# A change to a kernel

A Trainium2 kernel in raw Bass. Each change is traced through the code before it is run; then its result is given, and at the end why.

## The inputs

From the reference program:

~~~python
D_MODEL = 1024
BATCH = 1
SEQ = 1024
DEPTH = 1
PLE_DIM = 256
D_MIX = D_MODEL
GDN_HEADS = 4
GDN_DK = 128
GDN_DV = 128
GDN_QK_W = GDN_HEADS * GDN_DK
GDN_V_W = GDN_HEADS * GDN_DV
GDN_CONV = 4
GDN_CHUNK = 64
CONF_CH = D_MIX - GDN_V_W
CONF_WIDTH = 31
N_GROUPS = 8
EXPERTS_PER_GROUP = 8
N_EXPERTS = N_GROUPS * EXPERTS_PER_GROUP
TOP_K = 2
D_EXPERT = 256
MOE_BLOCK = 128
EPS = 1e-6
IN_COLS = 2 * GDN_QK_W + 2 * GDN_V_W + 2 * GDN_HEADS + 2 * CONF_CH
kernel_name = 'hybrid_gdn_conformer_hmoe_block'
_drawn_inputs = setup_inputs
def setup_inputs(seed: int = 0) -> dict:
    key = jax.random.key(seed)
    ks = jax.random.split(key, 24)
    f32 = jnp.float32
    def nrm(k, shape, scale):
        return jax.random.normal(k, shape, f32) * scale
    def gain(k, shape):
        return 1.0 + 0.05 * jax.random.normal(k, shape, f32)
    dt = jnp.exp(jax.random.uniform(ks[5], (DEPTH, GDN_HEADS), f32, np.log(1e-3), np.log(1e-1)))
    return {
        'x': nrm(ks[0], (BATCH, SEQ, D_MODEL), 1.0),
        'p': nrm(ks[1], (DEPTH, BATCH, SEQ, PLE_DIM), 1.0),
        'g_mix': gain(ks[2], (DEPTH, D_MODEL)),
        'w_in': nrm(ks[3], (DEPTH, D_MODEL, IN_COLS), D_MODEL ** -0.5),
        'w_conv_qkv': nrm(ks[4], (DEPTH, GDN_CONV, 2 * GDN_QK_W + GDN_V_W), GDN_CONV ** -0.5),
        'a_log': jnp.log(jax.random.uniform(ks[6], (DEPTH, GDN_HEADS), f32, 1.0, 16.0)),
        'dt_bias': dt + jnp.log(-jnp.expm1(-dt)),
        'g_gdn_out': gain(ks[7], (DEPTH, GDN_DV)),
        'b_glu': nrm(ks[8], (DEPTH, 2 * CONF_CH), 0.02),
        'w_conv_dw': nrm(ks[9], (DEPTH, CONF_WIDTH, CONF_CH), CONF_WIDTH ** -0.5),
        'b_conv_dw': nrm(ks[10], (DEPTH, CONF_CH), 0.02),
        'ln_conv_g': gain(ks[11], (DEPTH, CONF_CH)),
        'ln_conv_b': nrm(ks[12], (DEPTH, CONF_CH), 0.02),
        'w_out': nrm(ks[13], (DEPTH, D_MIX, D_MODEL), D_MIX ** -0.5),
        'g_moe': gain(ks[14], (DEPTH, D_MODEL)),
        'w_group_router': nrm(ks[15], (DEPTH, D_MODEL, N_GROUPS), D_MODEL ** -0.5),
        'w_expert_router': nrm(ks[16], (DEPTH, D_MODEL, N_EXPERTS), D_MODEL ** -0.5),
        'w_up': nrm(ks[17], (DEPTH, N_EXPERTS, D_MODEL, 2 * D_EXPERT), D_MODEL ** -0.5),
        'w_down': nrm(ks[18], (DEPTH, N_EXPERTS, D_EXPERT, D_MODEL), D_EXPERT ** -0.5),
        'g_ple': gain(ks[19], (DEPTH, D_MODEL)),
        'w_ple_gate': nrm(ks[20], (DEPTH, D_MODEL, D_MODEL), D_MODEL ** -0.5),
        'w_ple_proj': nrm(ks[21], (DEPTH, PLE_DIM, D_MODEL), PLE_DIM ** -0.5),
        'g_final': gain(ks[22], (D_MODEL,)),
    }
def setup_inputs(seed=0):
    import zlib
    import numpy as np
    out = dict(_drawn_inputs(seed))
    spreads = {}
    factors = {'b_glu': 3.714, 'ln_conv_b': 4.496, 'g_ple': 6.908}
    for name, (base, spread) in spreads.items():
        noise = np.random.default_rng([zlib.crc32(name.encode()), seed]).standard_normal(out[name].shape)
        drawn = base * np.exp(spread * noise) if base else spread * noise
        out[name] = __import__('jax').numpy.asarray(drawn.astype(out[name].dtype))
    for name, factor in factors.items():
        out[name] = (out[name] * factor).astype(out[name].dtype)
    return out
~~~

## The kernel

This version passes the check below. Parts that the changes do not touch are left out, as marked.

~~~python
from contextlib import ExitStack
import concourse.bass as bass
from concourse import mybir
P = 128
F32 = mybir.dt.float32
F32R = mybir.dt.float32r
F16 = mybir.dt.float16
BF16 = mybir.dt.bfloat16
I32 = mybir.dt.int32
ALU = mybir.AluOpType
ACT = mybir.ActivationFunctionType
AX = mybir.AxisListType
ds = bass.ds
# ... lines 14 to 18 left out
    def __init__(self, sem, names, credit=False):
        self.sem, self.names, self.next = sem, list(names), 0
# ... lines 21 to 30 left out
def hybrid_block_kernel(nc, x, p, g_mix, w_in, w_conv_qkv, a_log, dt_bias, g_gdn_out, b_glu,
                        w_conv_dw, b_conv_dw, ln_conv_g, ln_conv_b, w_out, g_moe, w_group_router,
                        w_expert_router, w_up, w_down, g_ple, w_ple_gate, w_ple_proj, g_final, out):
    T, D = x.shape[1], x.shape[2]
    NT, NJ = T // P, D // P
    H, DK = a_log.shape[1], g_gdn_out.shape[1]
    QKV = w_conv_qkv.shape[2]
    NQ = QKV // P
# ... lines 39 to 52 left out
    G2 = range(2)
    def sb(name, shape, dt=F32, ctx=None):
        return (ctx or top).enter_context(nc.sbuf_tensor(name, shape, dt))
    def psum(name, shape, dt=F32, ctx=None):
        return (ctx or top).enter_context(nc.psum_tensor(name, shape, dt))
    def sem(name):
        return top.enter_context(nc.semaphore(name))
    s_turn = sem("s_turn")
    def wait_alone(eng, sem_, value):
        eng.wait_ge(sem_, value)
        eng.sem_inc(s_turn, 1)
    def mm3(ps, lhs, rhs, first, last):
        for k, (a, b) in enumerate(((0, 0), (0, 1), (1, 0))):
            ins = nc.tensor.matmul(ps, lhs[a], rhs[b], start=first and k == 0, stop=last and k == 2)
        return ins
    with top:
        ident = sb("ident", [P, P])
# ... lines 70 to 73 left out
        qkvT = sb("qkvT", [P, NQ, T], ctx=proj)
# ... lines 75 to 87 left out
        def at_right(name, shape, dt=F32):
# ... lines 89 to 92 left out
        HF = [slice(0, 512), slice(512, 1024)]
# ... lines 94 to 102 left out
        def for_taps(name, shape, dt=F32):
# ... lines 104 to 125 left out
        kind = [n[0] for n in order]
# ... lines 127 to 150 left out
        with ExitStack() as c1:
# ... lines 152 to 186 left out
            def _(act):
# ... lines 188 to 212 left out
                def drain(b):
                    i, ps = num[b], ps_b[bank(b)]
                    if kind[b] == "u":
                        return
                    for h in G2:
# ... lines 218 to 224 left out
                        elif kind[b] == "z":
                            nc.scalar.activation(zT[:, i, HF[h]], ps[:, h, :], ACT.Copy).then_inc(a_drain, 1)
                        else:
# ... lines 228 to 232 left out
                            nc.scalar.activation(cin[c][:, KQ - 1 + 512 * h:KQ - 1 + 512 * (h + 1)], ps[:, h, :],
                                                 ACT.Copy).then_inc(a_drain, 1)
                def decay_inputs():
                    act.wait_ge(*p_steps.sem_at("ba"))
                    nc.scalar.activation(ba[:], ps_ba[:, :, 2 * H:4 * H], ACT.Copy).then_inc(*a_steps("ba"))
# ... lines 238 to 270 left out
                nc.scalar.activation(wba[:, :, 0:2 * H], wbraw[:], ACT.Copy).then_inc(*a_steps("ba_hi"))
# ... lines 272 to 282 left out
            def _(pool):
                done = 0
                def alone(ins):
# ... lines 286 to 288 left out
                    pool.wait_ge(g_mask, done)
# ... lines 290 to 298 left out
                for t in range(NT):
                    pool.wait_ge(a_sq, t + 1)
                    nc.gpsimd.tensor_scalar(ss[:, t:t + 1], ss[:, t:t + 1], 1.0 / D, EPS, ALU.mult, ALU.add).then_inc(*g_steps(f"ms{t}"))
# ... lines 302 to 320 left out
                for t in range(NT):
                    if t >= 2:
                        pool.wait_ge(*p_steps.sem_at(f"E{t - 2}"))
                    nc.gpsimd.tensor_tensor(GT[t % 2], sm["g"][:, t, :].unsqueeze(2).to_broadcast(F4),
                                            tri[:].unsqueeze(1).to_broadcast(F4), ALU.mult).then_inc(*g_steps(f"GT{t}"))
            @blk.vector
            def _(dve):
# ... lines 328 to 339 left out
                def low(t):
                    dve.wait_ge(a_hi, t + 1)
                    nc.vector.tensor_tensor(n1[1][:, :, t * P:(t + 1) * P], ps_x[t % 2],
                                            n1[0][:, :, t * P:(t + 1) * P].bitcast(F32), ALU.subtract).then_inc(v_lo, 1)
                def w_low(b):
                    dve.wait_ge(a_wh, b + 1)
                    nc.vector.tensor_tensor(wl[wslot(b)], wraw[b % 2][:], wh[wslot(b)].bitcast(F32),
                                            ALU.subtract).then_inc(v_low, 1)
# ... lines 348 to 368 left out
                nc.vector.tensor_tensor(wba[:, :, 2 * H:4 * H], wbraw[:], wba[:, :, 0:2 * H].bitcast(F32), ALU.subtract).then_inc(*v_steps("ba_lo"))
                dve.wait_ge(*a_steps.sem_at("vecs"))
                dve.wait_ge(*v_steps.sem_at("pad"))
                def gated(i, h):
# ... lines 373 to 375 left out
                    nc.vector.scalar_tensor_tensor(upad[:, KC - 1 + 512 * h:KC - 1 + 512 * (h + 1)], ps_b[bank(b)][:, h, :],
                                                   BGLU(i), gate[:, HF[h]], ALU.add, ALU.mult).then_inc(v_u, 1)
# ... lines 378 to 408 left out
                def softplus_inputs():
# ... lines 410 to 413 left out
                    nc.vector.tensor_tensor(sm["y"][:], ba[:, :, H:2 * H], dtb[:].unsqueeze(1).to_broadcast(hb), ALU.add).then_inc(*v_steps("y"))
# ... lines 415 to 426 left out
                    dve.wait_ge(*v_steps.sem_at("sp"))
# ... lines 428 to 513 left out
            def _(pe):
# ... lines 515 to 517 left out
                nc.tensor.transpose(ps_v[:, 1, 0:RV], vrow[0:RV, 1, :], ident[0:RV, 0:RV]).then_inc(*p_steps("vecs"))
# ... lines 519 to 531 left out
                def part(b, h, js):
                    w, ps = wslot(b), ps_b[bank(b)]
# ... lines 534 to 621 left out
        v_one = Steps(sem("dve_one"), ["ms", "rc", "bk"] + both("vb") + ["eq"] + both("c8", "cr") + ["ee"] + both("qk", "lt") + ["ec"] + elim)
# ... lines 623 to 629 left out
        with ExitStack() as c4:
# ... lines 631 to 674 left out
            def _(act):
# ... lines 676 to 684 left out
                def keys(i):
                    for g in G2:
# ... lines 687 to 689 left out
                        nc.scalar.activation(kt[i % 2][g][:], Bk[g][:], ACT.Copy).then_inc(*a_one(f"kt{g}"))
# ... lines 691 to 700 left out
                def blocks(i):
                    for g in G2:
# ... lines 703 to 705 left out
                        nc.scalar.activation(Y[g][:], A[g][0][:], ACT.Copy).then_inc(*a_one(f"y8{g}"))
                def kept(i, l):
                    for g in G2:
# ... lines 709 to 715 left out
                        else:
                            nc.scalar.activation(U[g][CK[1], :, CK[0]], A[g][0][CK[1], :, CK[1]], ACT.Copy).then_inc(*a_two(f"U{l}{g}"))
                def corner(i):
                    for g in G2:
                        act.wait_ge(*p_two.sem_at(f"Y6{g}", i))
                        nc.scalar.activation(Y[g][CK[0], :, CK[1]], A[g][1][CK[0], :, CK[0]], ACT.Copy, scale=-1.0).then_inc(*a_two(f"Y6{g}"))
# ... lines 722 to 733 left out
                def solved(i, g):
# ... lines 735 to 739 left out
                    nc.scalar.activation(va[:], Bk[1][:], ACT.Copy).then_inc(*a_two(f"va{g}"))
# ... lines 741 to 785 left out
            def _(pool):
                def scaled(i):
# ... lines 788 to 790 left out
                    for g in G2:
                        tab = dti[:, rows(i, g), :]
                        nc.gpsimd.tensor_tensor(tab, tab, brk[:, tile_of(i, g), :].unsqueeze(2).to_broadcast(F4), ALU.mult).then_inc(*g_one(f"dt{g}"))
                    for g in G2:
# ... lines 795 to 799 left out
                        nc.gpsimd.tensor_tensor(d8[g][:], dti[:, rows(i, g), :], blk8[:].unsqueeze(1).to_broadcast(F4), ALU.mult).then_inc(*g_one(f"d8{g}"))
                def level(i, l, g, to, done):
                    nc.gpsimd.tensor_tensor(to[:], LT[g][:], lev[:, l - 3:l - 2, :].to_broadcast(F4), ALU.mult).then_inc(*done)
# ... lines 803 to 829 left out
                def decayed(i, g):
# ... lines 831 to 833 left out
                    nc.gpsimd.tensor_tensor(Sg[:], S[g][:], gtc[:, rows(i, g)].unsqueeze(2).to_broadcast(F4), ALU.mult).then_inc(*g_two(f"Sg{g}"))
# ... lines 835 to 884 left out
            def _(dve):
# ... lines 886 to 906 left out
                def corners(i):
                    for g in G2:
                        dve.wait_ge(*p_one.sem_at(f"KK{g}", i))
                        dve.wait_ge(*g_one.sem_at(f"d8{g}", i))
                        nc.vector.tensor_tensor(d8[g][:], Bk[2 + g][:], d8[g][:], ALU.mult).then_inc(*v_one(f"c8{g}"))
                    for g in G2:
                        dve.wait_ge(*v_one.sem_at(f"c8{g}", i))
# ... lines 914 to 932 left out
                def start_blocks(i):
# ... lines 934 to 936 left out
                    nc.vector.tensor_copy(X8[:], dl8[:].unsqueeze(1).to_broadcast([P, 2 * H, BS])).then_inc(*v_one("ec"))
                def eliminate(i, columns):
                    for m in columns:
# ... lines 940 to 944 left out
                        nc.vector.tensor_tensor(X8[:, :, 0:m], X8[:, :, 0:m], tmp8[:, :, 0:m], ALU.subtract).then_inc(*v_one(f"ex{m}"))
# ... lines 946 to 969 left out
                def remainder(i, g):
# ... lines 971 to 975 left out
                    nc.vector.tensor_tensor(R[:], vb[i % 2][g][:], Bk[0][:], ALU.subtract).then_inc(*v_two(f"R{g}"))
# ... lines 977 to 1047 left out
            def _(pe):
# ... lines 1049 to 1059 left out
                def turn(i, c, g):
# ... lines 1061 to 1070 left out
                    heads(lambda h: nc.tensor.transpose(bank[:, h], qkvs[g][:, H * n + h], ident[:])).then_inc(*p_one(f"t{c}{g}"))
# ... lines 1072 to 1083 left out
                def blocks(i):
                    for g in G2:
# ... lines 1086 to 1088 left out
                        heads(lambda h: nc.tensor.transpose(A[g][0][:, h], X[g][:, h], ident[:])).then_inc(*p_one(f"Y8{g}"))
# ... lines 1090 to 1155 left out
                def turn_out(i, g):
# ... lines 1157 to 1161 left out
                    heads(lambda h: nc.tensor.transpose(Bk[g][:, h], on[g][:, h], ident[:])).then_inc(*p_two(f"ty{g}"))
# ... lines 1163 to 1271 left out
        def early(t, n):
            return isinstance(t, int) and t < n
        def tile(t):
            return hres[:, ds(t, 1), :] if not isinstance(t, int) else hres[:, t:t + 1, :]
        o_mh, o_ml, o_o0, o_o1, o_h0, o_h1, o_sq, o_ms, o_rs = (sem("out_" + n) for n in ("mh", "ml", "o0", "o1", "h0", "h1", "sq", "ms", "rs"))
        o_xn, o_T, o_xT, o_r, o_lg = (sem("out_" + n) for n in ("xn", "T", "xT", "r", "lg"))
        s_wo_hi, s_wo_lo = sem("s_wo_hi"), sem("s_wo_lo")
        s_wr, s_wrp, s_gb = sem("s_wr"), sem("s_wrp"), sem("s_gb")
        s_xr = [sem(f"s_xr{g}") for g in G2]
# ... lines 1281 to 1286 stand in the diff
            xr = [sb(f"xr{g}", [P, D], ctx=c5) for g in G2]
            xn2 = [sb(f"xn2{g}", [P, D], ctx=c5) for g in G2]
            xT = sb("xT", [P, NJ, P], ctx=c5)
            gB = sb("gB", [P, D], ctx=c5)
            wr = sb("wr", [P, NJ, NRP], ctx=c5)
            junk5 = sb("junk5", [P, D], BF16, c5)
            s1 = [sb(f"s1{g}", [P, 1], ctx=c5) for g in G2]
            r1 = [sb(f"r1{g}", [P, 1], ctx=c5) for g in G2]
            ps_o = psum("ps_o", [P, 2, 512], ctx=c5)
            ps_T = psum("ps_T", [P, NJ, P], ctx=c5)
            ps_r = psum("ps_r", [P, 512], ctx=c5)
            blk = c5.enter_context(nc.Block())
            @blk.sync
            def _(sp):
                for j in range(NWO, NJ):
                    sp.wait_ge(s_wo_lo, j - NWO + 1)
# ... lines 1303 to 1308 stand in the diff
                    else:
                        wait_alone(sp, o_h1, t + 1)
                        sp.dma_start(xr[g][:], x[0, ds((t + 2) * P, P), :]).then_inc(s_xr[g], 16)
                        wait_alone(sp, o_xn, t + 1)
                    sp.dma_start(xn_rows[ds(t * P, P), :], xn2[g][:]).then_inc(s_xn[g], 16)
# ... lines 1314 to 1317 left out
            def _(act):
# ... lines 1319 to 1322 left out
                def mix_high(t, g):
# ... lines 1324 to 1327 left out
                    nc.scalar.activation(mix[g][0][:, H:NJ, :], convT[:, :, tok], ACT.Copy).then_inc(o_mh, 1)
                def channels(t):
# ... lines 1330 to 1333 left out
                    nc.scalar.activation(xT[:, 4:8, :], ps_T[:, 4:8, :], ACT.Copy).then_inc(o_xT, 1)
                mix_high(0, 0)
                for j in range(NJ):
                    act.wait_ge(s_wo[j % NWO], 16 * (j // NWO + 2))
                    nc.scalar.activation(wo[0][:, j, :], wo_raw[j % NWO], ACT.Copy).then_inc(s_wo_hi, 1)
                def step(t, g, i, last):
# ... lines 1340 to 1345 left out
                    nc.scalar.activation(junk5[:].unsqueeze(1), tile(t), ACT.Square, scale=float(D) ** -0.5, accum_out=s1[g][:]).then_inc(o_sq, 1)
# ... lines 1347 to 1361 left out
            def _(dve):
                def mix_low(t, g):
# ... lines 1364 to 1366 left out
                    nc.vector.tensor_tensor(mix[g][1][:, H:NJ, :], convT[:, :, tok], mix[g][0][:, H:NJ, :].bitcast(F32),
                                            ALU.subtract).then_inc(o_ml, 1)
                def keep_logits(t):
                    dve.wait_ge(o_r, t + 1)
                    nc.vector.tensor_copy(logits[:, ds(t, 1), :], ps_r[:, 0:NR].unsqueeze(1)).then_inc(o_lg, 1)
                mix_low(0, 0)
                for j in range(NJ):
                    dve.wait_ge(s_wo_hi, j + 1)
                    nc.vector.tensor_tensor(wo[1][:, j, :], wo_raw[j % NWO], wo[0][:, j, :].bitcast(F32), ALU.subtract).then_inc(s_wo_lo, 1)
# ... lines 1376 to 1397 left out
            def _(pe):
# ... lines 1399 to 1405 left out
                def out_both():
                    for j in range(NJ):
                        pe.wait_ge(s_wo_lo, j + 1)
# ... lines 1409 to 1413 left out
                def transposes(t, g):
                    pe.wait_ge(o_xn, t + 1)
                    if not early(t, 1):
                        pe.wait_ge(o_xT, t)
                    for j in range(NJ):
                        last = nc.tensor.transpose(ps_T[:, j, :], xn2[g][:, j * P:(j + 1) * P], ident[:])
                    last.then_inc(o_T, 1)
# ... lines 1421 to 1451 left out
        def at_edge(name, shape, dt=F32):
            return edge.enter_context(nc.sbuf_tensor(name, shape, dt, side="right"))
        xg = [at_edge(f"xg{k}", [P, D]) for k in range(NS)]
        xg_x = at_edge("xg_x", [C, D])
# ... lines 1456 to 1458 left out
        def gather(to, count, index):
            nc.gpsimd.indirect_dma_start(to, None, xn_rows, bass.IndirectOffsetOnAxis(index, 0),
                                         bounds_check=T - 1, oob_is_err=False).then_inc(count, 16)
# ... lines 1462 to 1466 left out
        def fetch_up(sp, k, c, e):
            sp.dma_start(wup[k][c][:], up_p[:, e, :, :]).then_inc(s_up[k], 16)
# ... lines 1469 to 1474 stand in the diff
            i64 = sb("i64", [P, NE], ctx=c6)
            iP = sb("iP", [P, P], ctx=c6)
            iN = sb("iN", [P, NIP], ctx=c6)
            val = sb("val", [P, NT, 2], ctx=c6)
            stri = sb("stri", [P, P], BF16, c6)
            on16 = sb("on16", [P, P], BF16, c6)
            t8 = {n: sb("r8_" + n, W8, ctx=c6) for n in ("gd", "ge", "eq", "ca", "oh", "ing", "d", "e1", "c1", "o1", "d2", "e2", "c2")}
            t1 = {n: sb("r1_" + n, [P, NT, 1], ctx=c6) for n in ("gm", "gs", "gw", "gi", "m1", "i1", "m2", "i2", "ex", "dn", "rc")}
            t2 = {n: sb("r2_" + n, [P, NT, 2], ctx=c6) for n in ("ev", "rank", "m", "slot", "ovk", "pk", "a", "b", "c", "up", "ep", "pair", "mp", "mn")}
            big = sb("r_big", [P, NT, NG, 8], ctx=c6)
            oh = sb("r_oh", [P, NT, 2, NE], BF16, c6)
            ohs = sb("r_ohs", [P, NT, NE], BF16, c6)
            rt = sb("r_rt", [P, NT, NE], ctx=c6)
            w4 = sb("r_w4", [P, NT, 2, NE], ctx=c6)
            nxa, nex, cum, ovs, one64 = (sb("r_" + n, [P, NE], ctx=c6) for n in ("nxa", "nex", "cum", "ovs", "one64"))
            itf = sb("r_itf", [P, 2 * NT, NIP], ctx=c6)
            it16 = sb("r_it16", [P, 2 * NT, NIP], F16, c6)
            sl16 = sb("r_sl16", [P, 2 * NT, P], F16, c6)
# ... lines 1493 to 1501 stand in the diff
            def _(sp):
                for k in range(NS):
# ... lines 1504 to 1508 left out
            def _(dve):
                done = 0
                def then(ins, name=None):
                    nonlocal done
                    done += 1
                    ins.then_inc(s_rv, 1)
                    dve.wait_ge(s_rv, done)
# ... lines 1516 to 1601 left out
            def _(pool):
# ... lines 1603 to 1620 left out
                    nc.gpsimd.tensor_copy(gi[k][:], gidx[:, k:k + 1]).then_inc(s_idx, 1)
                for k in range(NS):
                    pool.wait_ge(s_idx, k + 1)
# ... lines 1624 to 1635 stand in the diff
                for t in range(NT):
                    last = nc.tensor.matmul(ps_tot[:, 0:NE], on16[:], ohs[:, t, :], start=t == 0, stop=t == NT - 1)
                last.then_inc(s_rp, 1)
                earlier = ps_pre[:].rearrange("p t e -> p (t e)")
                nc.tensor.matmul(earlier, stri[:], flat, start=True, stop=False)
# ... lines 1641 to 1653 stand in the diff
        N_X, N_0 = 3, 7
        wring.close()
        wgs = ExitStack()
        def pieces(first_, last_):
# ... lines 1658 to 1690 stand in the diff
            xgT_x = sb("xgT_x", [P, NJ, C], ctx=c7)
            sil_x = sb("sil_x", [C, FE], ctx=c7)
            hb_x = sb("hb_x", [C, FE], ctx=c7)
            hT_x = sb("hT_x", [P, NJF, C], ctx=c7)
            ye_x = qkvT[0:C, NT + 1, :]
# ... lines 1696 to 1700 left out
            ye = [qkvT[:, NT + 2 + k, :] for k in range(NS)]
            ps_x = [psum(f"ps_xg{h}", [P, NJ // 2, P], ctx=c7) for h in G2]
            ps_u = [psum(f"ps_u{k}", [P, 2 * FE], ctx=c7) for k in range(NS)]
            ps_h = psum("ps_hx", [P, NJF, 2 * P], ctx=c7)
# ... lines 1705 to 1716 left out
            def _(sp):
                def fetch_over(v):
                    e = sp.value_load(eov[0:1, ds(v, 1)], min_val=0, max_val=NE - 1)
                    wait_alone(sp, s_od, v + 1)
                    sp.dma_start(wup_x[:], up_p[:, ds(e, 1), :, :]).then_inc(s_oup, 16)
                    sp.dma_start(wdn_x[:], dn_p[:, ds(e, 1), :, :]).then_inc(s_odn, 16)
                def fetch_pairs(first_, last_):
                    with sp.Fori(first_, last_) as i:
                        for k in range(NS):
# ... lines 1726 to 1730 left out
                            for c in G2:
                                fetch_down(sp, k, c, ds(p + NS + NPR * c, 1))
# ... lines 1733 to 1741 left out
                for j in range(NWJ):
                    if j >= NRAW:
                        sp.wait_ge(s_wg_lo, j - NRAW + 1)
# ... lines 1745 to 1753 stand in the diff
                        sp.dma_start(gF, g_final.unsqueeze(0).partition_broadcast(P)).then_inc(s_gfin, 16)
                for k in range(NS):
                    sp.wait_ge(s_sto[k], 16 * NIT)
# ... lines 1757 to 1762 stand in the diff
                    nc.gpsimd.tensor_copy(gi[k][:], gidx[:, p]).then_inc(s_idx, 1)
                    wait_alone(pool, s_idx, count)
                    gather(xg[k][:], s_gat[k], gi[k][:, 0:1])
                def scatter(k, p, count):
                    nc.gpsimd.tensor_copy(si[k][:], sidx[:, p]).then_inc(s_idx, 1)
                    wait_alone(pool, s_idx, count)
                    nc.gpsimd.indirect_dma_start(y_rows, bass.IndirectOffsetOnAxis(si[k][:, 0:1], 0), ye[k], None,
                                                 bounds_check=2 * T - 1, oob_is_err=False).then_inc(s_sto[k], 16)
                def turn(i, k):
                    p = NS * i + k
                    wait_alone(pool, s_T, p - NS + 1)
                    fetch_tokens(k, ds(p, 1), 2 * p - NS + 1)
# ... lines 1775 to 1777 left out
                def over_tokens(v):
                    nc.gpsimd.tensor_copy(gi_x[:], gidx[0:C, ds(NPR + v, 1)]).then_inc(s_oidx, 1)
# ... lines 1780 to 1786 left out
                with pool.If(n_over > 0):
                    with pool.Fori(0, n_over) as v:
                        nc.gpsimd.tensor_copy(si_x[:], sidx[0:C, ds(NPR + v, 1)]).then_inc(s_oidx, 1)
# ... lines 1790 to 1792 left out
                        nc.gpsimd.indirect_dma_start(y_rows, bass.IndirectOffsetOnAxis(si_x[:, 0:1], 0), ye_x, None,
                                                     bounds_check=2 * T - 1, oob_is_err=False).then_inc(s_osto, 16)
# ... lines 1795 to 1805 left out
            def _(act):
                def tokens(k, p):
                    act.wait_ge(s_T, p + 1)
                    nc.scalar.activation(xgT[k][:, 0:HJ, :], ps_x[0][:], ACT.Copy).then_inc(s_x0, 1)
                def silu(k, p, rows=slice(0, P)):
                    act.wait_ge(s_u, p + 1)
# ... lines 1812 to 1819 stand in the diff
                    silu(k, p)
                    if not last:
                        tokens(1 - k, p + 1)
                    result(k, p, None if isinstance(i, int) and i == 0 else 16 * i)
                def weights_high(j):
                    act.wait_ge(s_wg[j % NRAW], 16 * (j // NRAW + 1))
                    nc.scalar.activation(wg[0][j], wg_raw[j % NRAW], ACT.Copy).then_inc(s_wg_hi, 1)
# ... lines 1827 to 1833 left out
                with act.If(n_over > 0):
                    with act.Fori(0, n_over) as v:
                        act.wait_ge(s_oT, v + 1)
                        nc.scalar.activation(xgT_x[:, 0:HJ, :], ps_x[0][:, :, 0:C], ACT.Copy).then_inc(s_ox0, 1)
# ... lines 1838 to 1840 left out
                        nc.scalar.activation(ye_x[:, HF[0]], ps_y[HC[0], 0, :], ACT.Copy).then_inc(s_oy0, 1)
# ... lines 1842 to 1857 left out
            def _(dve):
# ... lines 1859 to 1866 left out
                def hidden_turned(k, p):
                    dve.wait_ge(s_hT, p + 1)
                    if not first(p, NS):
                        dve.wait_ge(s_d, p - NS + 1)
# ... lines 1871 to 1878 stand in the diff
                    hidden(k, p)
                    if not last:
# ... lines 1881 to 1883 left out
                def weights_low(j):
                    dve.wait_ge(s_wg_hi, j + 1)
                    nc.vector.tensor_tensor(wg[1][j], wg_raw[j % NRAW], wg[0][j].bitcast(F32), ALU.subtract).then_inc(s_wg_lo, 1)
# ... lines 1887 to 1893 left out
                with dve.If(n_over > 0):
                    with dve.Fori(0, n_over) as v:
# ... lines 1896 to 1902 left out
                        nc.vector.tensor_copy(ye_x[:, HF[1]], ps_y[HC[0], 1, :]).then_inc(s_oy1, 1)
# ... lines 1904 to 1921 left out
            def _(pe):
# ... lines 1923 to 2005 left out
                    for k in range(NS):
                        pair(i, k)
# ... lines 2008 to 2015 stand in the diff
        with ExitStack() as c8:
# ... lines 2017 to 2032 stand in the diff
                    if last_pair(t):
                        sp.wait_ge(f_out, t + 1)
# ... lines 2035 to 2042 stand in the diff
                for g in G2:
                    sp.wait_ge(s_fo[g], 16 * NT // 2)
            @blk.scalar
            def _(act):
                def square(t, g, n):
                    nc.scalar.activation(junk8[n][:].unsqueeze(1), tile(t), ACT.Square, scale=float(D) ** -0.5,
                                         accum_out=s8[n][g][:]).then_inc((f_sqa, f_sqb)[n], 1)
                def square_ahead(t, g):
                    if not early(t, 1):
                        act.wait_ge(f_sqa, t)
                    wait_alone(act, f_y2, t + 1)
                    square(t, g, 0)
                def high(t, g):
# ... lines 2056 to 2066 stand in the diff
                def step(t, g, i, last):
                    act.wait_ge(f_g0, t + 1)
                    nc.scalar.activation(hn[g][:, HF[0]], ps_g[:, 0, :], ACT.Sigmoid).then_inc(f_sg0, 1)
                    if not last:
                        high(t + 1, 1 - g)
                    act.wait_ge(f_g1, t + 1)
                    nc.scalar.activation(hn[g][:, HF[1]], ps_g[:, 1, :], ACT.Sigmoid).then_inc(f_sg1, 1)
                    if not early(t, 1):
                        act.wait_ge(f_sqb, t)
                    wait_alone(act, f_h3, t + 1)
# ... lines 2077 to 2096 left out
            def _(dve):
                def add_experts(t, g, i):
                    def gate(k):
                        return gates[:, ds(t, 1), k:k + 1].squeeze(1)
                    dve.wait_ge(s_fy[g], 16 + 16 * i)
                    nc.vector.scalar_tensor_tensor(tile(t), yy[g].unsqueeze(1), gate(0), tile(t), ALU.mult, ALU.add).then_inc(f_y1, 1)
                    dve.wait_ge(s_fz[g], 16 + 16 * i)
                    dve.wait_ge(f_y1, t + 1)
                    nc.vector.scalar_tensor_tensor(tile(t), yz[g].unsqueeze(1), gate(1), tile(t), ALU.mult, ALU.add).then_inc(f_y2, 1)
                def scale(t, g):
                    dve.wait_ge(f_rsa, t + 1)
# ... lines 2108 to 2118 stand in the diff
                scale(0, 0)
                low(0, 0)
                def step(t, g, i, last):
# ... lines 2122 to 2130 stand in the diff
                    half(1)
                    dve.wait_ge(f_m1, t + 1)
                    nc.vector.tensor_tensor(tile(t), tile(t), hn[g][:].unsqueeze(1), ALU.add).then_inc(f_h3, 1)
# ... lines 2134 to 2136 left out
                    if not early(t, 2):
                        dve.wait_ge(s_fo[g], 16 * i)
                    nc.vector.scalar_tensor_tensor(ho[g].unsqueeze(1), tile(t), r8[1][g][:], gF.unsqueeze(1), ALU.mult, ALU.mult).then_inc(f_out, 1)
# ... lines 2140 to 2181 stand in the diff
        proj.close()
INS = ["x", "p", "g_mix", "w_in", "w_conv_qkv", "a_log", "dt_bias", "g_gdn_out", "b_glu", "w_conv_dw",
       "b_conv_dw", "ln_conv_g", "ln_conv_b", "w_out", "g_moe", "w_group_router", "w_expert_router",
       "w_up", "w_down", "g_ple", "w_ple_gate", "w_ple_proj", "g_final"]
def kernel(**inputs):
# ... lines 2187 to 2196 left out
    shape = tuple(inputs["x"].shape)
# ... lines 2198 to 2201 left out
~~~

## The check

Each version is built for the chip and then run in the instruction-level simulator with its race detector on. The run must end, and the outputs must be finite and agree with the reference within bounds. A version can fail by a data race, a semaphore race, a deadlock, NaN or inf, wrong values, a read of memory that it has not written, or a refusal by the build. The simulator fills memory that was never written with NaN and refuses most reads of bytes that still belong to an earlier tile. The race detector takes semaphore waits and drains, with what follows from them, as order. Queue order serves between TensorE's matmuls and transposes, except in the row-tile case below; on another engine it does not order a compute instruction's write after an earlier compute instruction's read, whatever the distance. It also counts as data races, when nothing orders them, two engines on one PSUM bank and 32-partition quadrant, reads included; two matmuls from different row tiles of one tiling mode into one bank and quadrant; and two Pool instructions in which different Q7 cores both read or both write the same 16 partitions, the cores being counted from each operand's start partition. A wait on an engine's compute instruction covers its earlier compute instructions. Most reads of SBUF or PSUM bytes last written under another tensor's name are refused, padding included.

## Change 1, to the kernel above

~~~diff
--- before.py
+++ after.py
@@ -1281,6 +1281,12 @@
         s_xn = [sem(f"s_xn{g}") for g in G2]
         s_half = sem("s_half")
         NRP = 96
+        PD = p.shape[3]
+        NJP = PD // P
+        pp_rows = nc.dram_tensor("pp_rows", (T, D), F32, kind="Internal").ap()
+        p_all = qkvT[:, NT + 2:NT + 4, :].rearrange("p a (t d) -> p (a t) d", d=PD)
+        wpp = qkvT[:, NT:NT + 2, :]
+        s_pin = sem("s_pin")
         with ExitStack() as c5:
             wo = [sb(f"wo_{n}", [P, NJ, D], F32R, c5) for n in ("hi", "lo")]
             mix = [[sb(f"mix_{n}{g}", [P, NJ, P], F32R, c5) for n in ("hi", "lo")] for g in G2]
@@ -1303,6 +1309,9 @@
                     sp.dma_start(wo_raw[j % NWO], w_out[0, j * P:(j + 1) * P, :]).then_inc(s_wo[j % NWO], 16)
                 for g in G2:
                     sp.dma_start(xr[g][:], x[0, g * P:(g + 1) * P, :]).then_inc(s_xr[g], 16)
+                sp.wait_ge(s_wo_lo, NJ)
+                sp.dma_start(p_all, p[0, 0].rearrange("(t q) d -> q t d", q=P)).then_inc(s_pin, 16)
+                sp.dma_start(wpp, w_ple_proj[0].rearrange("(j q) n -> q j n", q=P)).then_inc(s_pin, 16)
                 def step(t, g, i, last):
                     if last_pair(t):
                         sp.wait_ge(o_xn, t + 1)
@@ -1469,6 +1478,8 @@
         def fetch_down(sp, k, c, e):
             sp.dma_start(wdn[k][c], dn_p[:, e, :, :]).then_inc(s_dn[k], 16)
         s_iota, s_rv, s_ra, s_rp = sem("s_iota"), sem("s_rv"), sem("s_ra"), sem("s_rp")
+        e_T, e_pT, e_pp, e_out = (sem("ple_" + n) for n in ("T", "pT", "pp", "out"))
+        s_pps, s_ppl = sem("s_pps"), sem("s_ppl")
         W8 = [P, NT, NG]
         with ExitStack() as c6:
             i8 = sb("i8", [P, 8], ctx=c6)
@@ -1493,9 +1504,14 @@
             ta, te, tg = (sb("r_" + n, [P, NIP], ctx=c6) for n in ("ta", "te", "tg"))
             ce = sb("r_ce", [1, NOV, NE], BF16, c6)
             cf = sb("r_cf", [1, NOV], ctx=c6)
+            pT = [sb(f"pT{k}", [P, NJP, P], ctx=c6) for k in G2]
+            ppo = [sb(f"ppo{k}", [P, D], ctx=c6) for k in G2] * (NT // 2 - 1) + [qkvT[:, NT + 2 + k, :] for k in G2]
+            ps_pp = [psum(f"ps_pp{k}", [P, 2, 512], ctx=c6) for k in G2]
+            ps_pT = psum("ps_pT", [P, 512], ctx=c6)
             ps_pre = psum("ps_pre", [P, NT, NE], ctx=c6)
             ps_tot = psum("ps_tot", [P, 512], ctx=c6)
             ps_tab = psum("ps_tab", [P, 512], ctx=c6)
+            pq = ps_pT[:, 0:PD].rearrange("p (j c) -> p j c", j=NJP)
             blk = c6.enter_context(nc.Block())
             at = {}
             @blk.sync
@@ -1624,12 +1640,55 @@
                     gather(xg[k][:], s_gat[k], gi[k][:, 0:1])
             @blk.scalar
             def _(act):
+                def p_turned(t):
+                    act.wait_ge(e_T, t + 1)
+                    if t >= 2:
+                        act.wait_ge(e_pp, t - 1)
+                    nc.scalar.activation(pT[t % 2][:], pq, ACT.Copy).then_inc(e_pT, 1)
+                def p_out(t):
+                    act.wait_ge(e_pp, t + 1)
+                    if 2 <= t < NT - 2:
+                        act.wait_ge(s_pps, 16 * (t - 1))
+                    out_ = ppo[t] if t >= NT - 2 else ppo[t][:]
+                    nc.scalar.activation(out_, ps_pp[t % 2][:].rearrange("p h n -> p (h n)"), ACT.Copy).then_inc(e_out, 1)
+                    act.wait_ge(e_out, t + 1)
+                    act.dma_start(pp_rows[t * P:(t + 1) * P, :], out_).then_inc(s_pps if t < NT - 2 else s_ppl, 16)
                 act.wait_ge(s_rv, at["gd"])
                 nc.scalar.activation(t8["ge"][:], t8["gd"][:], ACT.Exp).then_inc(s_ra, 1)
+                p_turned(0)
+                p_turned(1)
                 act.wait_ge(s_rv, at["m2"])
                 nc.scalar.activation(t1["ex"][:], t1["m2"][:], ACT.Exp).then_inc(s_ra, 1)
+                p_out(0)
+                for t in range(2, NT):
+                    p_turned(t)
+                    p_out(t - 1)
+                p_out(NT - 1)
+                act.wait_ge(s_pps, 16 * (NT - 2))
             @blk.tensor
             def _(pe):
+                def p_turn(t):
+                    if t:
+                        pe.wait_ge(e_pT, t)
+                    for j in range(NJP):
+                        last = nc.tensor.transpose(pq[:, j, :], p_all[:, t, j * P:(j + 1) * P], ident[:])
+                    last.then_inc(e_T, 1)
+                def p_product(t):
+                    pe.wait_ge(e_pT, t + 1)
+                    if t >= 2:
+                        pe.wait_ge(e_out, t - 1)
+                    for h in G2:
+                        for j in range(NJP):
+                            last = nc.tensor.matmul(ps_pp[t % 2][:, h, :], pT[t % 2][:, j, :], wpp[:, j, HF[h]], start=j == 0, stop=j == NJP - 1)
+                    last.then_inc(e_pp, 1)
+                def p_products(first_, last_):
+                    for t in range(first_, last_):
+                        if t + 1 < NT:
+                            p_turn(t + 1)
+                        p_product(t)
+                pe.wait_ge(s_pin, 32)
+                p_turn(0)
+                p_products(0, 2)
                 pe.wait_ge(s_iota, 9)
                 pe.wait_ge(s_rv, at["ohs"])
                 flat = ohs[:].rearrange("p t e -> p (t e)")
@@ -1641,13 +1700,15 @@
                 for t in range(1, NT):
                     last = nc.tensor.matmul(earlier[:, NE * t:], on16[:], flat[:, :NE * (NT - t)], start=False, stop=t == NT - 1)
                 last.then_inc(s_rp, 1)
+                p_products(2, 5)
                 pe.wait_ge(s_rv, at["onehots"])
                 for n in range(2 * NT):
                     last = nc.tensor.matmul(ps_tab[:, 0:NIP], sl16[:, n, :], it16[:, n, :], start=n == 0, stop=n == 2 * NT - 1)
                 last.then_inc(s_rp, 1)
+                p_products(5, NT)
         wup_x = sb("wup_x", [P, NJ, 2 * FE], ctx=wring)
         wdn_x = sb("wdn_x", [P, NJF, D], ctx=wring)
-        NWJ = NJ + p.shape[3] // P
+        NWJ = NJ
         NRAW, NAHEAD = 4, 2
         s_wg = [sem(f"s_wg{s}") for s in range(NRAW)]
         s_wg_hi, s_wg_lo = sem("s_wg_hi"), sem("s_wg_lo")
@@ -1658,33 +1719,31 @@
             return {j: [sb(f"wg{j}_{n}", [P, D], F32R, wgs) for n in ("hi", "lo")] for j in range(first_, last_)}
         homes = pieces(N_X, N_0)
         homes.update(pieces(N_0, NWJ))
-        sb("wg_skip", [P, 2 * D], ctx=wgs)
+        ppr = [sb(f"ppr{g}", [P, D], ctx=wgs) for g in G2]
+        sb("wg_skip", [P, 4 * D], ctx=wgs)
         homes.update(pieces(0, N_X))
         wg = [[homes[j][n][:] for j in range(NWJ)] for n in G2]
         def wrow(j):
-            j -= p.shape[3] // P
-            return w_ple_gate[0, j * P:(j + 1) * P, :] if j >= 0 else w_ple_proj[0, p.shape[3] + j * P:p.shape[3] + (j + 1) * P, :]
-        p_tok = p
+            return w_ple_gate[0, j * P:(j + 1) * P, :]
         s_sto = [sem(f"s_sto{k}") for k in range(NS)]
         s_T, s_x0, s_x1, s_u, s_sil, s_h, s_hT, s_hx, s_d, s_y0, s_y1 = (
             sem("moe_" + n) for n in ("T", "x0", "x1", "u", "sil", "h", "hT", "hx", "d", "y0", "y1"))
         s_ogat, s_oup, s_odn, s_osto, s_oidx = (sem("over_" + n) for n in ("gat", "up", "dn", "sto", "idx"))
         s_oT, s_ox0, s_ox1, s_ou, s_osil, s_oh, s_ohT, s_ohx, s_od, s_oy0, s_oy1 = (
             sem("over_" + n) for n in ("T", "x0", "x1", "u", "sil", "h", "hT", "hx", "d", "y0", "y1"))
-        PD = p.shape[3]
-        NJP = PD // P
         s_gfin = sem("s_gfin")
         s_fy = [sem(f"s_fy{g}") for g in G2]
         s_fz = [sem(f"s_fz{g}") for g in G2]
         s_fp = [sem(f"s_fp{g}") for g in G2]
         yy = [convT[:, g, :] for g in G2]
         yz = [convT[:, 2 + g, :] for g in G2]
-        pin = [sb(f"pin{g}", [P, PD], ctx=wgs) for g in G2]
         gP = zT[:, 2, :]
         gF = zT[:, 3, :]
         def fetch_rows(sp, t, g):
             for y, k, there in ((yy[g], 0, s_fy[g]), (yz[g], 1, s_fz[g])):
                 sp.dma_start(y.unsqueeze(1), y_rows[ds(k * T + t * P, P), :].unsqueeze(1)).then_inc(there, 16)
+        def fetch_ple(sp, t, g):
+            sp.dma_start(ppr[g][:].unsqueeze(1), pp_rows[ds(t * P, P), :].unsqueeze(1)).then_inc(s_fp[g], 16)
         with ExitStack() as c7:
             gi_x = sb("gi_x", [C, 1], I32, c7)
             si_x = sb("si_x", [C, 1], I32, c7)
@@ -1745,9 +1804,6 @@
                     elif j >= NAHEAD:
                         sp.wait_ge(s_T, NPR - NRAW + j + 1)
                     sp.dma_start(wg_raw[j % NRAW], wrow(j)).then_inc(s_wg[j % NRAW], 16)
-                    if j == NAHEAD:
-                        for g in G2:
-                            sp.dma_start(pin[g][:], p_tok[0, 0, g * P:(g + 1) * P, :]).then_inc(s_fp[g], 16)
                     if j == NRAW:
                         sp.wait_ge(s_d, NPR - 1)
                         sp.dma_start(gP, g_ple.partition_broadcast(P)).then_inc(s_gfin, 16)
@@ -1757,6 +1813,9 @@
                 sp.wait_ge(s_d, NPR)
                 for g in G2:
                     fetch_rows(sp, g, g)
+                sp.wait_ge(s_ppl, 32)
+                for g in G2:
+                    fetch_ple(sp, g, g)
             @blk.gpsimd
             def _(pool):
                 def fetch_tokens(k, p, count):
@@ -1812,8 +1871,7 @@
                     nc.scalar.activation(sil[k][rows], ps_u[k][rows, 0:FE], ACT.Silu).then_inc(s_sil, 1)
                 def result(k, p, free, rows=slice(0, P)):
                     act.wait_ge(s_d, p + 1)
-                    if free is not None:
-                        act.wait_ge(s_sto[k], free)
+                    act.wait_ge(s_sto[k], free) if free is not None else act.wait_ge(s_ppl, 32)
                     nc.scalar.activation(ye[k][rows, HF[0]], ps_y[rows, 0, :], ACT.Copy).then_inc(s_y0, 1)
                 def pair(i, k, last=False):
                     p = NS * i + k
@@ -1871,8 +1929,7 @@
                     nc.vector.tensor_copy(hT[k][:], ps_h[:, :, 0:P]).then_inc(s_hx, 1)
                 def result(k, p, free, rows=slice(0, P)):
                     dve.wait_ge(s_d, p + 1)
-                    if free is not None:
-                        dve.wait_ge(s_sto[k], free)
+                    dve.wait_ge(s_sto[k], free) if free is not None else dve.wait_ge(s_ppl, 32)
                     nc.vector.tensor_copy(ye[k][rows, HF[1]], ps_y[rows, 1, :]).then_inc(s_y1, 1)
                 def pair(i, k, last=False):
                     p = NS * i + k
@@ -2008,8 +2065,7 @@
                 for k in range(NS):
                     pair(NIT - 1, k, k == NS - 1)
         f_y1, f_y2, f_sqa, f_msa, f_rsa, f_hn, f_T, f_hi, f_lo = (sem("fin_" + n) for n in ("y1", "y2", "sqa", "msa", "rsa", "hn", "T", "hi", "lo"))
-        f_Tp, f_phi, f_plo = (sem("fin_" + n) for n in ("Tp", "phi", "plo"))
-        f_pp, f_g0, f_g1, f_sg0, f_sg1, f_m0, f_m1, f_h3 = (sem("fin_" + n) for n in ("pp", "g0", "g1", "sg0", "sg1", "m0", "m1", "h3"))
+        f_g0, f_g1, f_sg0, f_sg1, f_m0, f_m1, f_h3 = (sem("fin_" + n) for n in ("g0", "g1", "sg0", "sg1", "m0", "m1", "h3"))
         f_sqb, f_msb, f_rsb, f_out = (sem("fin_" + n) for n in ("sqb", "msb", "rsb", "out"))
         s_fo = [sem(f"s_fo{g}") for g in G2]
         edge.close()
@@ -2017,16 +2073,12 @@
             hn = [sb(f"hn{g}", [P, D], ctx=c8) for g in G2]
             ho = [zT[:, g, :] for g in G2]
             hx = [[sb(f"hx_{n}{g}", [P, NJ, P], F32R, c8) for n in ("hi", "lo")] for g in G2]
-            px = [[sb(f"px_{n}{g}", [P, NJP, P], F32R, c8) for n in ("hi", "lo")] for g in G2]
             junk8 = [sb(f"junk8{n}", [P, D], BF16, ctx=c8) for n in "ab"]
             s8 = [[sb(f"s8{n}{g}", [P, 1], ctx=c8) for g in G2] for n in "ab"]
             r8 = [[sb(f"r8{n}{g}", [P, 1], ctx=c8) for g in G2] for n in "ab"]
             ps_g = psum("ps_gate", [P, 2, 512], ctx=c8)
-            ps_p = psum("ps_pp", [P, 2, 512], ctx=c8)
             ps_h = psum("ps_hT", [P, NJ, P], ctx=c8)
-            ps_q = psum("ps_pT", [P, 512], ctx=c8)
             blk = c8.enter_context(nc.Block())
-            pq = ps_q[:, 0:PD].rearrange("p (j c) -> p j c", j=NJP)
             @blk.sync
             def _(sp):
                 def step(t, g, i, last):
@@ -2035,8 +2087,8 @@
                     else:
                         wait_alone(sp, f_y2, t + 1)
                         fetch_rows(sp, t + 2, g)
-                        wait_alone(sp, f_T, t + 1)
-                        sp.dma_start(pin[g][:], p[0, 0, ds((t + 2) * P, P), :]).then_inc(s_fp[g], 16)
+                        wait_alone(sp, f_m1, t + 1)
+                        fetch_ple(sp, t + 2, g)
                         wait_alone(sp, f_out, t + 1)
                     sp.dma_start(out[0, ds(t * P, P), :], ho[g]).then_inc(s_fo[g], 16)
                 over_tiles(sp, step)
@@ -2056,11 +2108,7 @@
                     act.wait_ge(f_T, t + 1)
                     if not early(t, 2):
                         act.wait_ge(f_g1, t - 1)
-                    if not early(t, 1):
-                        nc.scalar.activation(px[g][0][:], pq, ACT.Copy)
                     nc.scalar.activation(hx[g][0][:], ps_h[:], ACT.Copy).then_inc(f_hi, 1)
-                act.wait_ge(f_Tp, 1)
-                nc.scalar.activation(px[0][0][:], pq, ACT.Copy).then_inc(f_phi, 1)
                 square_ahead(0, 0)
                 square_ahead(1, 1)
                 high(0, 0)
@@ -2108,11 +2156,7 @@
                     nc.vector.scalar_tensor_tensor(hn[g][:].unsqueeze(1), tile(t), r8[0][g][:], gP.unsqueeze(1), ALU.mult, ALU.mult).then_inc(f_hn, 1)
                 def low(t, g):
                     dve.wait_ge(f_hi, t + 1)
-                    if not early(t, 1):
-                        nc.vector.tensor_tensor(px[g][1][:], pq, px[g][0][:].bitcast(F32), ALU.subtract)
                     nc.vector.tensor_tensor(hx[g][1][:], ps_h[:], hx[g][0][:].bitcast(F32), ALU.subtract).then_inc(f_lo, 1)
-                dve.wait_ge(f_phi, 1)
-                nc.vector.tensor_tensor(px[0][1][:], pq, px[0][0][:].bitcast(F32), ALU.subtract).then_inc(f_plo, 1)
                 add_experts(0, 0, 0)
                 add_experts(1, 1, 0)
                 dve.wait_ge(s_gfin, 32)
@@ -2122,9 +2166,10 @@
                     if not last:
                         scale(t + 1, 1 - g)
                     def half(h):
-                        dve.wait_ge(f_pp, t + 1)
+                        if h == 0:
+                            dve.wait_ge(s_fp[g], 16 + 16 * i)
                         dve.wait_ge((f_sg0, f_sg1)[h], t + 1)
-                        nc.vector.tensor_tensor(hn[g][:, HF[h]], hn[g][:, HF[h]], ps_p[:, h, :], ALU.mult).then_inc((f_m0, f_m1)[h], 1)
+                        nc.vector.tensor_tensor(hn[g][:, HF[h]], hn[g][:, HF[h]], ppr[g][:, HF[h]], ALU.mult).then_inc((f_m0, f_m1)[h], 1)
                     half(0)
                     if not last:
                         low(t + 1, 1 - g)
@@ -2140,42 +2185,28 @@
                 over_tiles(dve, step)
             @blk.tensor
             def _(pe):
-                def turn_p(g):
-                    for j in range(NJP):
-                        last = nc.tensor.transpose(pq[:, j, :], pin[g][:, j * P:(j + 1) * P], ident[:])
-                    return last
-                def transposes(t, g, i):
-                    pe.wait_ge(s_fp[g], 16 + 16 * i)
+                def transposes(t, g):
                     pe.wait_ge(f_hn, t + 1)
                     if not early(t, 1):
                         pe.wait_ge(f_lo, t)
-                        turn_p(g)
                     for j in range(NJ):
                         last = nc.tensor.transpose(ps_h[:, j, :], hn[g][:, j * P:(j + 1) * P], ident[:])
                     last.then_inc(f_T, 1)
-                def product(ps, x_, j0, n, h, done):
-                    for j in range(n):
-                        last = mm3(ps[:, h, :], [x_[0][:, j, :], x_[1][:, j, :]],
-                                   [wg[0][j0 + j][:, HF[h]], wg[1][j0 + j][:, HF[h]]], j == 0, j == n - 1)
-                    if done:
-                        last.then_inc(done, 1)
-                pe.wait_ge(s_fp[0], 16)
-                turn_p(0).then_inc(f_Tp, 1)
-                pe.wait_ge(f_plo, 1)
-                product(ps_p, px[0], 0, NJP, 0, None)
-                product(ps_p, px[0], 0, NJP, 1, f_pp)
-                transposes(0, 0, 0)
+                def product(x_, h, done):
+                    for j in range(NJ):
+                        last = mm3(ps_g[:, h, :], [x_[0][:, j, :], x_[1][:, j, :]],
+                                   [wg[0][j][:, HF[h]], wg[1][j][:, HF[h]]], j == 0, j == NJ - 1)
+                    last.then_inc(done, 1)
+                transposes(0, 0)
                 def step(t, g, i, last):
                     pe.wait_ge(f_lo, t + 1)
                     if not early(t, 1):
-                        pe.wait_ge(f_m0, t)
-                        product(ps_p, px[g], 0, NJP, 0, None)
-                        pe.wait_ge(f_m1, t)
-                        product(ps_p, px[g], 0, NJP, 1, f_pp)
-                    product(ps_g, hx[g], NJP, NJ, 0, f_g0)
+                        pe.wait_ge(f_sg0, t)
+                        pe.wait_ge(f_sg1, t)
+                    product(hx[g], 0, f_g0)
                     if not last:
-                        transposes(t + 1, 1 - g, i + g)
-                    product(ps_g, hx[g], NJP, NJ, 1, f_g1)
+                        transposes(t + 1, 1 - g)
+                    product(hx[g], 1, f_g1)
                 over_tiles(pe, step)
         wgs.close()
         route.close()
~~~

### Trace

1. The diff, hunk by hunk.
 - c5 prologue: adds DRAM `pp_rows`, `p_all` (qkvT slots 10 and 11), `wpp` (slots 8 and 9) and semaphore `s_pin`.
 - c5 sync: waits `s_wo_lo` at NJ, then issues two loads on `s_pin`.
 - c6: adds semaphores `e_T, e_pT, e_pp, e_out, s_pps, s_ppl`, tiles `pT` and `ppo`, and PSUM `ps_pp` (two tensors) and `ps_pT`.
 - c6 ACT and PE: add the PLE transpose, product, evacuation and store.
 - Ring: NWJ drops from 10 to 8, `ppr` replaces `pin`, and `wg_skip` grows.
 - c7: `fetch_ple` is added after `s_ppl`, and each first `result` waits `s_ppl` at 32.
 - c8: the px, ps_p and ps_q path is removed, `half` multiplies by `ppr`, and `product` keeps only the gate weights.

2. Shapes. NQ = 1536/128 = 12, so slots 8 to 11 exist. `p_all` is two slots of 1024, seen as 8 pieces of 256; the source `"(t q) d -> q t d"` is [128, 8, 256]. `wpp` is [128, 2, 1024] from 256 rows. In both, dim 0 carries the partitions, as the Trainium skill requires of SBUF patterns. These shapes agree.

3. Do the loads overwrite live bytes? The definition of `wo_raw` is left out. `sp.wait_ge(s_wo_lo, NJ)` follows all eight DVE subtractions, each of which followed its `s_wo_hi`, so every reader of `wo_raw` has finished. Any other c5 user of slots 8 to 11 is not printed. `s_pin` takes two DMAs, but its only printed wait, `pe.wait_ge(s_pin, 32)`, needs the whole total, so a mixture of the two cannot satisfy it early.

4. c6 PSUM. `ps_pp` takes 2 × 2 banks, and `ps_pT`, `ps_pre` (8 × 64 = 512 fp32), `ps_tot` and `ps_tab` take one each: 8 banks, exactly full. A matmul half is 512 fp32, one bank. Stationary `pT` and moving `wpp` are both fp32 in SBUF. The operands are legal.

5. Handshakes on `pq` and `pT`.
 - Tile 0: PE turns it (e_T = 1) and ACT copies it to `pT[0]` (e_pT = 1).
 - `p_turn(1)` waits e_pT 1, so `pq` has been read by then.
 - `p_product(0)` waits e_pT 1. `p_turned(2)` waits e_pp 1, so `pT[0]` is free.
 - `p_product(2)` waits e_out 1, so `ps_pp[0]` has been drained. `p_product(7)` waits e_out 6, the drain of tile 5, which used the same tensor.

 No PE and ACT access to one of these banks is left unordered.

6. Can this stall? PE first runs turn 0, turn 1, product 0, turn 2, product 1. These need only `p_turned(0)` and `p_turned(1)`, which ACT runs before waiting on `m2`. ACT then does `p_out(0)`, `p_turned(2)`, `p_out(1)` and so on. `products(2, 5)` reaches turn 5 and product 4. ACT's `p_turned(6)` needs e_T 7, issued after the table matmuls. Those need `onehots` from DVE, while ACT's `ex` was already delivered. No cycle appears in the printed lines.

7. The stores. `ppo` for t = 0..5 alternates two tiles; t = 6 and 7 use slots 10 and 11. The write and store lines are `nc.scalar.activation(out_, ...).then_inc(e_out, 1)`, `act.wait_ge(e_out, t + 1)` and `act.dma_start(...).then_inc(s_pps ...)`. ACT waits for its own write before the DMA reads it, so the store reads finished data.

8. Reuse of `ppo`: is store 0 known complete when tile 2 is written into `ppo[0]`? The guard is `if 2 <= t < NT - 2: act.wait_ge(s_pps, 16 * (t - 1))`.
 - Run: `p_out(0)` issues store 0 on `s_pps`. `p_out(1)` has no `s_pps` wait and issues store 1 on the same semaphore. `p_out(2)` waits `s_pps >= 16`.
 - By then up to 32 increments are possible, 16 from each store, and nothing between the two issues waits for store 0.
 - The Trainium skill on DMA states that engines finish independently, that completion is not FIFO per issuing engine, and that two DMAs in flight sharing one semaphore can pass a wait early because the later one's increments fill the count.
 - So 16 can be reached with, say, 8 from store 0 and 8 from store 1. The wait does not identify store 0.

9. Does another line close it? Between the two issues ACT waits e_T 3, e_pp 1 and e_pp 2, all PE increments, and e_out, its own. None depends on a store. The ACT queue does not order DMA completion. At t = 3 the wait is 32 with three stores issued; at t = 5 it is 64 with five issued. Each has one extra store in flight. The final `act.wait_ge(s_pps, 16 * (NT - 2))` is 96 of 96 and sound, but comes after these. The surrounding kernel keeps one semaphore per slot for its alternating stores (`s_sto[k]`, `s_fo[g]`, `s_xn[g]`); this new code does not. The fault stands: different increments can meet the wait, and `ppo[0]` may be rewritten while store 0 still reads it.

10. Slots 10 and 11 as store sources. `p_out(6)` overwrites tiles 0 to 3 of `p_all` after e_pp 7, and `p_out(7)` tiles 4 to 7 after e_pp 8; every transpose precedes those products on PE. `s_ppl` carries two stores and is waited at 32 by both writers of `ye` when `free is None`, and by sync before `fetch_ple`. That total is complete, so this pair is sound.

11. Ring offsets. Previously 7 pieces (56 KiB) plus 8 KiB of skip gave 64 KiB before `pieces(0, N_X)`. Now 5 pieces (40 KiB), `ppr` (8 KiB) and 16 KiB of skip give 64 KiB again, so the later homes do not move. `ppr` is filled after `s_d` reaches NPR. The order against the overflow loop is in unseen lines.

12. c8. Tiles 0 and 1 of `ppr` arrive with s_fp = 16, and DVE waits `16 + 16 * i` in half 0, which half 1 follows. The refill of tile t + 2 waits `f_m1` at t + 1, after both halves have read. With ps_p gone, `ps_g` reuse is held by `f_sg0` and `f_sg1` at t. The removed waits `f_Tp, f_phi, f_plo, f_pp` guarded only deleted buffers. Nothing here fails on the printed lines.

13. Weighing. The one fault is the partial wait on `s_pps` with two or more stores outstanding, met first at `p_out(2)`. The ambiguity lies in the program's structure rather than in one unlucky timing, so a detector that tracks which increments can meet a wait should report it. The possible overwrite of `ppo[0]` follows from the same line and ranks second. The forecast is a semaphore race; the doubt is whether the detector credits the ACT queue with DMA order.

Verdict before the run: it fails with a semaphore race (chance of passing: 17 in 100).

### Result

The version failed with a semaphore race.

~~~text
SemaphoreRace: Activation (I-6253) waits for semaphore $186 s_pps >= 16, which can be met by Activation (I-6240) (incremented it to 16) and also by Activation (I-6247) (incremented it to 32): on hardware the wait may pass after either.
~~~

## Trying a fix

Steps 8 and 9 found this fault. I-6253 is `p_out(2)`'s wait for 16 on `s_pps`; I-6240 and I-6247 are stores 0 and 1, reaching 16 and 32. The wait must count all `t` stores issued by then, `16 * t`, which needs no further semaphore.

~~~diff
--- before.py
+++ after.py
@@ -1649,5 +1649,5 @@
                     act.wait_ge(e_pp, t + 1)
                     if 2 <= t < NT - 2:
-                        act.wait_ge(s_pps, 16 * (t - 1))
+                        act.wait_ge(s_pps, 16 * t)
                     out_ = ppo[t] if t >= NT - 2 else ppo[t][:]
                     nc.scalar.activation(out_, ps_pp[t % 2][:].rearrange("p h n -> p (h n)"), ACT.Copy).then_inc(e_out, 1)
~~~

At t = 2 to 5 the wait asks for 32, 48, 64 and 80, exactly what stores 0 to t - 1 add, so no subset meets it and the reused `ppo` tile is free. Store t is issued later on ACT, so its increment cannot disturb the wait. No wait asks for an unissued store, so no deadlock arises, and no space or semaphore is added. The store no longer overlaps the next evacuation. The remaining risk is a second fault in c7 or c8 hidden so far. Chance of passing: 85 in 100.

The patched version passed the check.

The run confirms that `s_pps >= 16 * t` cures the fault (not run on a chip). It adds more order than needed: at t = 2 to 5 every earlier store must land. Hence "must count all `t` stores" holds only while both `ppo` tiles share one semaphore: one semaphore per `ppo` tile could wait only for store t - 2. "The store no longer overlaps the next evacuation" holds only for stores 1 to 4; stores 0, 5 and 6 still can.

## Why change 1 failed

The rule comes from the Trainium skill on DMA: engines finish independently, completion is not FIFO per issuing engine, and two DMAs in flight sharing a semaphore can pass a wait early. A chip can therefore rewrite `ppo[0]` while store 0 still reads it, spoiling rows of `pp_rows` (not run). Before the change these stores did not exist: the PLE product stayed in `ps_p` and was read there.

The trace in hindsight. The forecast of a semaphore race was right. Steps 8 and 9 decided it, and both hold.

Step 13's doubt, whether the detector credits the ACT queue with DMA order, is settled for the increments of stores 0 and 1 on `s_pps`: it does not. The data race on `ppo[0]` that step 13 ranked second was not the reported failure. Steps 3 and 11 left the other users of slots 8 to 11 and the overflow order to unprinted lines; the patched version keeps both unchanged and passes.

To carry over. When several DMAs count on one semaphore, compare each wait value with the total of all DMAs issued by then. A DMA beyond that value is harmless if it is ordered after the wait or after the completion of the DMAs that the wait counts; ordered after neither, it can fill the count, and the wait does not name the DMA that frees the tile.
